# A change to a kernel

A Trainium2 kernel in raw Bass. Each change is traced through the code before it is run; then its result is given, and at the end why.

## The inputs

From the reference program:

~~~python
D_MODEL = 2048
BATCH = 1
SEQ = 256
DEPTH = 2
DEC_BATCH = 8
DEC_SEQ = 1
PAST_LEN = 2048
PAGE_SIZE = 128
MIX_WIDTH = D_MODEL
N_MEM = 256
MEM_HEADS = 4
MEM_HEAD_DIM = 128
MEM_WIDTH = MEM_HEADS * MEM_HEAD_DIM
TOK_WIDTH = MIX_WIDTH - MEM_WIDTH
FOX_HEAD_DIM = 128
FOX_HEADS = TOK_WIDTH // FOX_HEAD_DIM
RWKV_HEAD_DIM = 64
RWKV_HEADS = TOK_WIDTH // RWKV_HEAD_DIM
DECAY_LORA = 96
ICLR_LORA = 96
SHIFT_DIM = 3 * TOK_WIDTH + DECAY_LORA + ICLR_LORA
FOX_IN = 3 * TOK_WIDTH + FOX_HEADS + MEM_WIDTH + MIX_WIDTH
RWKV_IN = SHIFT_DIM + MEM_WIDTH + MIX_WIDTH
FOX_SPLITS = (TOK_WIDTH, 2 * TOK_WIDTH, 3 * TOK_WIDTH, 3 * TOK_WIDTH + FOX_HEADS, 3 * TOK_WIDTH + FOX_HEADS + MEM_WIDTH)
RWKV_SPLITS = (SHIFT_DIM, SHIFT_DIM + MEM_WIDTH)
SHIFT_SPLITS = (TOK_WIDTH, 2 * TOK_WIDTH, 3 * TOK_WIDTH, 3 * TOK_WIDTH + DECAY_LORA)
N_FOX_LAYERS = (DEPTH + 1) // 2
N_RWKV_LAYERS = DEPTH // 2
Q_BLOCK = 128
RMS_EPS = 1e-6
GN_EPS = 64e-5
NEG_INF = -1e30
~~~

The reference program's inputs, by name, type and shape:

~~~text
x_prompt: float32 [1, 256, 2048]
x_sample: float32 [8, 1, 2048]
cache_fox_k: float32 [1, 160, 128, 12, 128]
cache_fox_v: float32 [1, 160, 128, 12, 128]
cache_fox_logf: float32 [1, 160, 128, 12]
cache_mem_k: float32 [2, 8, 256, 4, 128]
cache_mem_v: float32 [2, 8, 256, 4, 128]
state_rwkv_wkv: float32 [1, 8, 24, 64, 64]
state_rwkv_shift: float32 [1, 8, 1, 4800]
page_table: int32 [8, 16]
mem_prompt: float32 [1, 256, 2048]
g_pre: float32 [2, 2048]
g_post: float32 [2, 2048]
g_mem: float32 [2, 2048]
w_mem: float32 [2, 2048, 1024]
w_o: float32 [2, 2048, 2048]
fox_w_in: float32 [1, 2048, 7180]
fox_b_f: float32 [1, 12]
rwkv_w_in: float32 [1, 2048, 7360]
rwkv_mu: float32 [1, 4800]
rwkv_w0: float32 [1, 1536]
rwkv_w_w2: float32 [1, 96, 1536]
rwkv_a0: float32 [1, 1536]
rwkv_w_a2: float32 [1, 96, 1536]
rwkv_k_k: float32 [1, 1536]
rwkv_k_a: float32 [1, 1536]
rwkv_r_k: float32 [1, 1536]
rwkv_ln_w: float32 [1, 1536]
rwkv_ln_b: float32 [1, 1536]
~~~

## The kernel

This version passes the check below. Parts that the changes do not touch are left out, as marked.

~~~python
from contextlib import ExitStack
import numpy as np
import concourse.bass as bass
from concourse import mybir
F32 = mybir.dt.float32
I32 = mybir.dt.int32
ALU = mybir.AluOpType
ACT = mybir.ActivationFunctionType
AX = mybir.AxisListType
P = 128
D = 2048
KT = D // P
NPR = 256
NS = 8
T = NPR + NS
# ... lines 16 to 24 left out
U = 256
# ... lines 26 to 33 left out
AR = 11930
# ... lines 35 to 70 left out
UNITS = [("wq", n, "q", 2 * n) for n in range(6)] + [("wqm0", n, "qm", 2 * n) for n in range(2)]
# ... lines 72 to 76 left out
    for name, unit, kind in (("wkv", 2 * n, "k"), ("wkv", 2 * n + 1, "v")):
# ... lines 78 to 99 left out
M_WO0 = 2 * len(UNITS)
UNITS += [("wo0", n, "wo", 2 * n) for n in range(8)]
M_OF = {(u[2], u[3] + t): 2 * n + t for n, u in enumerate(UNITS) for t in range(2)}
M_LORA, M_QM1, M_RKV, M_G1, M_WO1 = 88, 90, 94, 130, 146
# ... lines 104 to 109 stand in the diff
NPG = [NS if x == MS else PAGES for x in STREAMS]
KST = [sum(NPG[:n]) for n in range(N_STREAMS + 1)]
NK = KST[-1]
V_OVER = NK - KRING
K_FILLS, V_FILLS = NK // KRING, NK // VRING
# ... lines 115 to 125 left out
CST = [sum(NCH[:n]) for n in range(N_STREAMS + 1)]
# ... lines 127 to 157 left out
        for part in [(*x, n) for n in range(4)] if x[0] == "unit" else [x]:
# ... lines 159 to 162 left out
def trunk_step(nc, I, O):
    ctx = ExitStack()
    with ctx:
        def sb(name, shape, dt=F32):
            return ctx.enter_context(nc.sbuf_tensor(name, shape, dt))
        sems = {}
        def sem(name):
            if name not in sems:
                sems[name] = ctx.enter_context(nc.semaphore(name))
            return sems[name]
        xT = sb("xT", [P, KT, T])
        qT = xT
        hT = sb("hT", [P, KT, T])
        oT = sb("oT", [P, KT, T])
        gT = sb("gT", [P, KT, T])
        wring = sb("wring", [P, 2, KT * U])
# ... lines 179 to 189 left out
        arena = sb("arena", [P, AR])
# ... lines 191 to 203 left out
        psum = ctx.enter_context(nc.psum_tensor("psum", [P, 8, 512], F32))
# ... lines 205 to 226 left out
        S = r0.take(2, PAGES * FH)
# ... lines 228 to 263 left out
        sq0 = re.take(2, T)
        acc0, accg, accx, accxx, prx, inv2 = (re.take(T) for _ in range(6))
# ... lines 266 to 304 left out
        sq1, acc1 = sx[:, 0:2, :], sx[:, 2, :]
# ... lines 306 to 322 left out
        rw1 = Region(wring[:, :, :].rearrange("p a n -> p (a n)"), 2 * KT * U)
# ... lines 324 to 327 left out
        kpg = wring[:, :, :].rearrange("p a n -> p (a n)").rearrange("p (r n) -> p r n", r=NS)
        rl = Region(arena[:, late_at:late_at + 2048], 2048)
        qb1 = rl.take(3, MH * P)
        ov1 = rl.take(4 * P)
        rl2 = Region(arena[:, late2_at:late2_at + 2 * T], 2 * T)
        SM1 = rl2.take(2, 32)
        PM1 = rl2.take(96)
        mx1, dg1, ps1 = (rl2.take(32) for _ in range(3))
# ... lines 336 to 341 stand in the diff
        gpre = lambda l: gvec[:, 0, l, :]
        gpost = lambda l: gvec[:, 1, l, :]
        gmem = lambda l: gvec[:, 2, l, :]
        memv = gflat[:, 0:KT * NMEM].rearrange("p (k t) -> p k t", k=KT)
        memv0 = oT[:, :, 0:NMEM]
# ... lines 347 to 351 left out
            def do(self, ins):
                self.n += 1
                ins.then_inc(self.s, 1)
                self.eng.wait_ge(self.s, val(self.i, self.per, self.n))
# ... lines 356 to 361 left out
        near = nc.dram_tensor("near", (4, 8, BLK * BLK), F32, kind="Internal").ap()
        solvedU = nc.dram_tensor("solved_u", (4, 8, BLK * BLK), F32, kind="Internal").ap()
        solvedT = nc.dram_tensor("solved_t", (4, 8, BLK * BLK), F32, kind="Internal").ap()
        vcols = nc.dram_tensor("vcols", (2, NS, 64), F32, kind="Internal").ap()
        block = ctx.enter_context(nc.Block())
        @block.sync
        def _(sp):
            sp.dma_start(gvec[:, :, :, :].rearrange("p a l k -> p (a l k)"), I["gvec"]).then_inc(sem("vec_in"), 16)
            for c in range(4):
                sp.dma_start(xT[:, 4 * c:4 * c + 4, :], I["xT"][:, 4 * c:4 * c + 4, :]).then_inc(sem(f"x_quarter{c}"), 16)
                part = slice(4 * c * U, (4 * c + 4) * U)
                sp.dma_start(wring[:, 0, part], I["wq"][0][:, part]).then_inc(sem(f"w_quarter{c}"), 16)
            sp.dma_start(cst[:, :], I["consts"]).then_inc(sem("const_in"), 16)
            def unit(arr, index, slot, full="w_full"):
                dst = wring[:, slot, :]
                if isinstance(index, int):
                    src = arr[index]
                else:
# ... lines 380 to 385 stand in the diff
                    unit(I[name], index, u % 2, "w0_full")
                if u == 1:
                    sp.dma_start(gflat[:, 0:KT * NMEM], I["memT"].rearrange("p k t -> p (k t)")).then_inc(sem("mem_in"), 16)
                    sp.dma_start(bf[:, :], I["bf"]).then_inc(sem("vec_in2"), 16)
                    sp.dma_start(muL[:, :], I["muL"]).then_inc(sem("vec_in2"), 16)
                    sp.dma_start(lnv[:, :, :].rearrange("p a b -> p (a b)"), I["lnv"]).then_inc(sem("vec_in2"), 16)
                    sp.dma_start(shL[:, :, :], I["shL"]).then_inc(sem("vec_in2"), 16)
                if (kind, first) == ("wo", 2):
                    sp.wait_ge(sem("u_out"), 1)
# ... lines 395 to 397 left out
                    sp.dma_start(xT[:, :, :], I["xT"]).then_inc(sem("x_in2"), 16)
            sp.wait_ge(sem("p_done"), M_LORA - 2)
            for n in range(2):
                sp.dma_start(wring[:, 0, n * KT * LORA:(n + 1) * KT * LORA], I["wl"][n]).then_inc(sem("w_full0"), 16)
            sp.wait_ge(sem("p_done"), M_LORA)
            unit(I["wqm1"], 0, 1)
            def pair(index, name, dst, full):
# ... lines 405 to 409 left out
            sp.wait_ge(sem("p_done"), M_LORA + 2)
# ... lines 411 to 414 left out
            sp.wait_ge(sem("p_done"), M_QM1 + 4)
            sp.dma_start(masks, I["masks"]).then_inc(sem("masks_in"), 16)
# ... lines 417 to 429 left out
            def late_unit(v):
                sp.wait_ge(sem("p_done"), M_G1 - 3 if v == 0 else M_G1 if v < 3 else M_G1 + 2 * (v - 3) + 2)
                sp.dma_start(gunit[:, v % 3, :], I["wg1"][v] if v < 8 else I["wo1"][v - 8]).then_inc(sem(f"u_full{v % 3}"), 16)
# ... lines 433 to 444 left out
                    sp.wait_ge(sem("p_done"), M_RKV + 3 * (o + 2))
# ... lines 446 to 474 left out
            pool.wait_ge(sem("p_done"), 2)
# ... lines 476 to 492 left out
                    pool.wait_ge(sem("v_used"), n - VRING + 1)
# ... lines 494 to 502 left out
        def _(pe):
            mm = nc.tensor.matmul
            def tile(m, rhs, n):
# ... lines 506 to 510 left out
                if bank < 2:
                    pe.wait_ge(sem("p_free"), m + 1)
                for k in range(KT):
                    last = mm(psum[:, bank, 0:n], w[:, k, t * P:(t + 1) * P], rhs[:, k, 0:n], start=(k == 0), stop=(k == KT - 1))
                last.then_inc(sem("p_done"), 1)
            def half_tile(m, half, rhs, n):
                u, t, slot = m // 2, m % 2, m // 2 % 2
                if half == 0:
                    if t == 0:
                        pe.wait_ge(sem(f"w0_full{slot}"), 16 * (u // 2 + u % 2))
                    pe.wait_ge(sem("p_free"), m + 1)
# ... lines 522 to 524 left out
                if half:
                    last.then_inc(sem("p_done"), 1)
            def first_tiles():
                for c in range(4):
                    pe.wait_ge(sem(f"w_quarter{c}"), 16)
                    pe.wait_ge(sem("h_out"), c + 1)
                    for t in range(2):
# ... lines 532 to 534 left out
                        if c == 3:
                            last.then_inc(sem("p_done"), 1)
            def lora_tiles(after):
                pe.wait_ge(sem("w_full0"), 32)
                for t in range(2):
                    pe.wait_ge(sem("p_free"), M_LORA + t + 1)
                for k in range(KT):
                    if k % 4 == 0:
                        pe.wait_ge(sem("h_out"), after + k // 4 + 1)
                    for t in range(2):
                        m = M_LORA + t
                        w = wring[:, 0, t * KT * LORA:(t + 1) * KT * LORA].rearrange("p (k n) -> p k n", k=KT)
                        last = mm(psum[0:LORA, m % 2, 0:T], w[:, k, :], hT[:, k, :], start=(k == 0), stop=(k == KT - 1))
                        if k == KT - 1:
                            last.then_inc(sem("p_done"), 1)
            def memory_queries():
                for t in range(4):
# ... lines 552 to 554 left out
                    w = wring[:, slot, :].rearrange("p (k n) -> p k n", k=KT)
                    pe.wait_ge(sem("p_free"), m + 1)
                    for k in range(KT):
                        last = mm(psum[:, m % 2, 0:T], w[:, k, t % 2 * P:(t % 2 + 1) * P], hT[:, k, :], start=(k == 0), stop=(k == KT - 1))
                    last.then_inc(sem("p_done"), 1)
            def late_half(m, half):
                v, t = (m - M_G1) // 2, m % 2
                if half == 0:
                    if t == 0:
                        pe.wait_ge(sem(f"u_full{v % 3}"), 16 * (v // 3 + 1))
# ... lines 565 to 576 stand in the diff
                        pe.wait_ge(sem("n_sq"), k // 4 + 1)
                    last = mm(A[:, 0:n], ones, buf[:, k, 0:n], start=(k == 0), stop=(k == KT - 1))
                last.then_inc(sem("n_ss"), 1)
            def scores(o, keys, queries, causal):
# ... lines 581 to 623 left out
            def memory_rows(layer, h):
                pe.wait_ge(sem("p_free"), M_OF[f"m{layer}", MH + h] + 1 + 2)
                pe.wait_ge(sem(B_FREE["mr", layer, h][0]), B_FREE["mr", layer, h][1])
# ... lines 627 to 629 left out
            def value_rows(n):
                pe.wait_ge(sem("p_free"), M_OF["v", 2 * n + 1] + 1 + 2)
# ... lines 632 to 643 left out
            def step(name, *at):
                if name == "unit":
                    _, _, kind, first = UNITS[at[0]]
# ... lines 647 to 665 left out
                            pe.wait_ge(sem("p_free"), M_OF["m0", 3] + 1 + 2)
# ... lines 667 to 669 left out
                        pe.wait_ge(sem("p_free"), M_OF["k", h // 2 * 2 + 1] + 1 + 2)
                        scores(at[0], kvp[:, h % 2, 0:NPR], qT[:, h, 0:NPR], True)
                elif name == "T":
                    pe.wait_ge(sem(B_FREE["T", at[0]][0]), B_FREE["T", at[0]][1])
# ... lines 674 to 683 left out
            def spread_queries(n, c):
                x, nth = STREAMS[n], CST[n] + c
                pe.wait_ge(sem("qb_c"), nth)
                if nth < 2:
                    pe.wait_ge(sem("p_free"), M_OF["q", 4 * c + 3] + 1 + 2)
# ... lines 689 to 691 left out
                    pe.wait_ge(sem("p_free"), M_OF["qm", 3] + 1 + 2)
# ... lines 693 to 735 left out
                last.then_inc(sem("v_used"), 1)
# ... lines 737 to 742 left out
            def late_step(name, n):
                if name == "q":
                    nth = CST[-1] + n
# ... lines 746 to 761 left out
                elif name == "values":
# ... lines 763 to 772 left out
                    last.then_inc(sem("v_used"), 1)
# ... lines 774 to 778 left out
            for u in range(6):
                if u == 0:
# ... lines 781 to 783 left out
                    mm(A[:, 0:T], ones, oT[:, 4, 0:T], start=True, stop=True).then_inc(sem("n_ss"), 1)
# ... lines 785 to 805 left out
            pe.wait_ge(sem("p_free"), M_OF["q", 11] + 1 + 2)
            spread_queries(0, 2)
            for slot in range(SLOTS):
                done = V_ENDS.get(slot)
                if done is not None:
                    turn_outputs(*done)
                steps = SLOT_STEPS[slot]
                if done is not None and steps and steps[0][0] == "unit":
# ... lines 814 to 824 left out
                        denominators(n)
                for x in steps:
                    step(*x)
                for x in SPREAD_AT.get(slot, ()):
# ... lines 829 to 836 stand in the diff
            lora_tiles(8)
            memory_queries()
            def turn_of(o):
                fill, prepare, solve, late = (0 <= n < RP for n in (o + 2, o + 1, o, o - 1))
                b, a = o % 2, (o + 1) % 2
                w = runit[:, b, :].rearrange("p (k n) -> p k n", k=KT)
                def project_part(n):
                    if (o, n) in EARLY_AT:
                        late_half(M_G1 + EARLY_AT[o, n] // 2, EARLY_AT[o, n] % 2)
# ... lines 846 to 850 left out
                    if n % 4 == 0:
                        pe.wait_ge(sem("p_free"), m + 1)
# ... lines 853 to 857 left out
                    if n % 4 == 3:
                        last.then_inc(sem("p_done"), 1)
# ... lines 860 to 915 left out
                def level_d(n):
# ... lines 917 to 925 left out
                    for q in range(4):
                        x, at0, W = X[:, q // 2, :], (q % 2) * 256, Wsb[:, q * P:(q + 1) * P]
                        if n == 0:
                            U = TU16[:, q, P:2 * P]
# ... lines 930 to 986 left out
                if not prepare and fill:
                    heads = {0: "S0", 2: "T0 S1", 3: "O0", 4: "T1 S2", 5: "O1", 6: "T2 S3", 7: "O2", 8: "T3", 9: "O3"}
                    for n in range(12):
                        project_part(n)
                        for x in heads.get(n, "").split():
                            h = int(x[1])
                            nth = MH + FH + h
                            if x == "S0":
                                pe.wait_ge(sem("p_free"), M_QM1 + 4 + 2)
# ... lines 996 to 1041 left out
            pe.wait_ge(sem("lr_out"), 1)
            for o in range(-2, RP + 1):
                turn_of(o)
            for n in range(EARLY, 32):
# ... lines 1046 to 1053 stand in the diff
        def _(act):
            ac = nc.scalar.activation
            act.dma_start(wfb, I["wf"]).then_inc(sem("wf_in"), 16)
            act.sem_inc(sem("p_free"), 2)
            def tile_out(i, per, m, dst, n, func=ACT.Copy, scale=1.0, width=P, then=None):
                act.wait_ge(sem("p_done"), val(i, per, m + 1))
                ac(dst, psum[0:width, m % 2, 0:n], func, scale=scale).then_inc(sem("p_free"), 1)
            def dyn(buf, i, k):
                return buf[:, bass.ds(i + k, 1), :].rearrange("p a t -> p (a t)")
# ... lines 1063 to 1075 stand in the diff
                    act.wait_ge(sem("stored_mem"), 32)
                    act.wait_ge(sem("mr_t"), MH)
                act.wait_ge(sem("p_done"), m + 1)
                ac(kmT[:, n, :] if n < MH else mvT[:, n - MH, :], psum[:, m % 2, 0:NMEM], ACT.Copy).then_inc(sem("p_free"), 1)
                if n == 2 * MH - 1:
                    act.wait_ge(sem("p_free"), m + 1 + 2)
                    act.dma_start(O["mk"][layer], kmT[:, :, :].rearrange("p h t -> p (h t)")).then_inc(sem("stored_mem"), 16)
                    act.dma_start(O["mv"][layer], mvT.rearrange("p h t -> p (h t)")).then_inc(sem("stored_mem"), 16)
            def kv_tile(kind, m, n):
                j = n % 2
                if kind == "k" and j == 0:
# ... lines 1087 to 1089 left out
                b = 2 * (kind == "v") + j
                act.wait_ge(sem("p_done"), m + 1)
                ac(kvp[:, b, :], psum[:, m % 2, 0:T], ACT.Copy)
                ac((kS, vS)[kind == "v"][:, n, :], psum[:, m % 2, NPR:T], ACT.Copy).then_inc(sem("p_free"), 1)
                if j == 1:
                    act.wait_ge(sem("p_free"), m + 1 + 2)
# ... lines 1096 to 1104 left out
            def turned(o, causal, PTw):
                act.wait_ge(sem("at_t"), o + 1)
                act.wait_ge(sem("at_y"), o)
                if causal:
                    ac(PTw[:, 0, :], B[:, 0:NPR], ACT.Copy)
                    ac(PTw[:, 1, P:NPR], B[:, NPR + P:2 * NPR], ACT.Copy).then_inc(sem("at_pt"), 1)
                else:
                    ac(PTw[:, :, :].rearrange("p a t -> p (a t)"), B[:, :], ACT.Copy).then_inc(sem("at_pt"), 1)
            def weighed(o, dst):
                act.wait_ge(sem("at_y"), o + 1)
                ac(dst, Y[:, 0:NPR], ACT.Copy).then_inc(sem("at_o"), 1)
            def step(name, *at):
                if name == "unit":
                    _, _, kind, first = UNITS[at[0]]
                    for t in (at[1] // 2,) if at[1] % 2 else ():
# ... lines 1120 to 1124 left out
                        elif kind == "g":
                            if n == 0:
                                act.wait_ge(sem("p_done"), M_MEM1 + 1)
# ... lines 1128 to 1130 left out
                elif name == "f" and at[0] == 0:
                    act.wait_ge(sem("f_vec"), 1)
                    ac(ftmp, ftmp, ACT.Exp, scale=-1.0).then_inc(sem("f_act"), 1)
# ... lines 1134 to 1143 left out
                elif name == "mr":
                    layer, h = at
# ... lines 1146 to 1159 left out
            def queries_out(n, c):
                x, nth = STREAMS[n], CST[n] + c
# ... lines 1162 to 1172 left out
                    act.wait_ge(sem("v_used"), KST[n - 1])
# ... lines 1174 to 1180 left out
                act.wait_ge(sem("v_used"), KST[n] + (4 * part + 4 if mem else PAGES))
# ... lines 1182 to 1192 left out
            def late_step(name, n):
                if name == "q":
                    act.wait_ge(sem("qb_t"), CST[-1] + n + 1)
                    if n >= 3:
                        act.wait_ge(sem("k_used"), NK + n - 2)
                    ac(qb1[:, n % 3, :], Wp, ACT.Copy).then_inc(sem("qb_c"), 1)
# ... lines 1199 to 1201 left out
                elif name == "values":
                    act.wait_ge(sem("v_used"), NK + n + 1)
                    if n:
                        act.wait_ge(sem("ov_t"), OV_TURNS + n)
                    ac(ov1, Vp, ACT.Copy).then_inc(sem("ov_c"), 1)
                elif name == "out":
                    act.wait_ge(sem("ov_t"), OV_TURNS + n + 1)
                    src = Vp.rearrange("p (m c) -> p m c", m=4)[:, :, 0:100:33]
                    ac(o11[:, 4 * n:4 * n + 4, :], src, ACT.Copy).then_inc(sem("ov_c"), 1)
# ... lines 1211 to 1217 left out
            for u in range(6):
# ... lines 1219 to 1226 left out
                if u == 4:
                    queries_out(0, 1)
                    for nth, c in enumerate((1, 2, 0)):
                        act.wait_ge(sem("d_t"), nth + 1)
                        ac(DS.rearrange("p (n h) -> p h n", h=FH)[:, 4 * c:4 * c + 4, :],
                           (Wp, Xp, Vp)[c].rearrange("p (h n) -> p h n", h=4), ACT.Copy).then_inc(sem("lf_d"), 1)
            queries_out(0, 2)
            nth = 0
            for slot in range(SLOTS + 1):
                if slot in V_ENDS:
                    outputs_turned(*V_ENDS[slot], nth)
                    nth += 1
# ... lines 1239 to 1248 left out
                    queries_out(*x)
                if slot == MERGE_AT:
                    act.wait_ge(sem("mg_in"), 1)
                    ac(e1, e1, ACT.Exp)
# ... lines 1253 to 1259 stand in the diff
                act.wait_ge(sem("x_new"), c + 1)
                for k in range(4 * c, 4 * c + 4):
                    last = ac(hT[:, k, :], xT[:, k, :], ACT.Copy, scale=gpre(1)[:, k:k + 1])
                last.then_inc(sem("h_out"), 1)
# ... lines 1264 to 1269 left out
            ac(wlT[0:LORA, 1, :], sx[0:LORA, 1, :], ACT.Copy).then_inc(sem("lr_out"), 1)
            def turn_of(o):
# ... lines 1272 to 1279 left out
                def projected(t):
# ... lines 1281 to 1292 left out
                    act.wait_ge(sem("p_done"), m + 1)
                    ac(pb[:, t, 1:T + 1], psum[:, m % 2, 0:T], ACT.Copy)
                    ac(shout[:, 3 * (o + 2) + t, :], psum[:, m % 2, NPR - 1:T], ACT.Copy)
                    ac(pm[:, t, :], psum[:, m % 2, 0:T], ACT.Copy, scale=om[:, b, t:t + 1]).then_inc(sem("p_free"), 1)
                def level(n):
                    if solve:
                        act.wait_ge(sem("lv_w"), 3 * o + n + 1)
                        if n < 2:
                            ac(Wsb, Wp, ACT.Copy).then_inc(sem("ws_out"), 1)
                        else:
                            ac(Wsb[64:P, 0:256], Wp[64:P, 0:256], ACT.Copy).then_inc(sem("ws_out"), 1)
# ... lines 1304 to 1308 left out
                def right_side(c):
                    if solve:
                        act.wait_ge(sem("c_y"), 2 * o + c + 1)
                        ac(CT, (Y, Wp)[c][:, 0:P], ACT.Copy, scale=-1.0).then_inc(sem("ct_out"), 1)
                def right_turned(c):
                    if solve:
                        act.wait_ge(sem("c_t"), 2 * o + c + 1)
                        ac(Cn, Vp[:, c * 256:c * 256 + P], ACT.Copy).then_inc(sem("c_out"), 1)
# ... lines 1317 to 1324 left out
                if not prepare and fill:
                    own_share()
                    for x in "E0 T0 E1 p0 W0 T1 E2 W1 T2 E3 p1 W2 T3 W3 p2".split():
                        n = int(x[1])
                        nth = MH + FH + n
# ... lines 1330 to 1349 left out
                if prepare:
# ... lines 1351 to 1355 left out
                    ac(lw[:, NPR:T], lw[:, NPR:T], ACT.Exp, scale=-EXPM).then_inc(sem("ex_out"), 1)
# ... lines 1357 to 1371 left out
                if prepare:
                    act.wait_ge(sem("nm_zero"), 1)
                    act.wait_ge(sem("gm_out"), 4 * (o + 2))
                    for n in range(2):
# ... lines 1376 to 1378 left out
                        for s in range(0, P, 2 * m):
                            last = ac(NM[s:s + m, n, :, s + m:s + 2 * m], GM[s:s + m, a, :, s + m:s + 2 * m], ACT.Copy)
# ... lines 1381 to 1392 left out
            for n in range(EARLY, 32):
                if n % 2:
                    tile_out(None, 1, M_G1 + n // 2, gT[:, n // 2, :], T, func=ACT.Silu)
                if n in LATE:
# ... lines 1397 to 1403 stand in the diff
                act.dma_start(O["yT"][:, 4 * c * T:(4 * c + 4) * T], xT[:, 4 * c:4 * c + 4, :].rearrange("p k t -> p (k t)"))\
                    .then_inc(sem("stored_y"), 16)
            act.wait_ge(sem("stored_y"), 64)
            act.wait_ge(sem("stored_lf"), 16)
# ... lines 1408 to 1412 left out
        def _(dve):
            v_ = nc.vector
            tt, ts, stt = v_.tensor_tensor, v_.tensor_scalar, v_.scalar_tensor_tensor
# ... lines 1416 to 1420 left out
            def inverse_root(o, n, buf):
                dve.wait_ge(sem("n_ss"), o + 1)
                ts(buf[:, 0:n], A[:, 0:n], 1.0 / D, RMS_EPS, ALU.mult, ALU.add).then_inc(sem("n_ms"), 1)
# ... lines 1424 to 1429 left out
            def largest_score(o, causal, nm_):
# ... lines 1431 to 1442 left out
                ts(nm_, mxk, -1.0, None, ALU.mult).then_inc(sem("at_m"), 1)
# ... lines 1444 to 1450 left out
            def step(name, *at):
                if name == "f" and at[0] == 0:
# ... lines 1453 to 1459 left out
                    tt(fpT, fpT, ftmp, ALU.subtract).then_inc(sem("f_vec"), 1)
# ... lines 1461 to 1478 left out
                    dve.wait_ge(sem("p_free"), M_OF["v", FH - 1] + 1 + 2)
# ... lines 1480 to 1488 left out
                    dve.wait_ge(sem("p_free"), M_OF["g", 4 * c + 3] + 1 + 2)
# ... lines 1490 to 1542 left out
            def less_largest(n):
# ... lines 1544 to 1549 left out
                s3 = S[:, n % 2, :].rearrange("p (g h) -> p g h", h=FH)
# ... lines 1551 to 1564 left out
            def merge():
# ... lines 1566 to 1570 left out
                tt(e2, selfS, mall, ALU.subtract).then_inc(sem("mg_in"), 1)
# ... lines 1572 to 1586 left out
            def memory_samples():
# ... lines 1588 to 1598 left out
                dve.wait_ge(sem("k_used"), NK + NS)
# ... lines 1600 to 1602 left out
                ts(dg1[0:32, :], ident[0:32, 0:32], m121[0:32, 0:1], None, ALU.mult).then_inc(sem("sm_dg"), 1)
                dve.wait_ge(sem("sm_mb"), n + 1)
                tt(SM1, SM1, A[:, 256:288].unsqueeze(1).to_broadcast([P, 2, 32]), ALU.subtract).then_inc(sem("sm_sub"), 1)
                dve.wait_ge(sem("sm_e"), n + 1)
                v_.tensor_reduce(ps1, PM1[:, 0:64].rearrange("p (t c) -> p c t", t=2), AX.X, ALU.add).then_inc(sem("sm_ps"), 1)
# ... lines 1608 to 1610 left out
                ch.do(tt(oT[:, FH:KT, NPR:T], o11.rearrange("p m h -> p h m"), rden1.rearrange("p m h -> p h m"), ALU.mult))
            def gated(c):
                rows4 = slice(4 * c, 4 * c + 4)
                dve.wait_ge(sem("p_free"), M_G1 + 4 * c + 4 + 2)
                split = min(max(EARLY // 2, rows4.start), rows4.stop)
                for src, a, b in ((sg, rows4.start, split), (gT, split, rows4.stop)):
# ... lines 1617 to 1656 stand in the diff
            def residual(c, buf):
                rows4 = slice(4 * c, 4 * c + 4)
                ch.do(tt(oT[:, rows4, :], oT[:, rows4, :], buf.unsqueeze(1).to_broadcast([P, 4, T]), ALU.mult))
                return tt(xT[:, rows4, :], xT[:, rows4, :], oT[:, rows4, :], ALU.add)
            quad, total = oT[:, 0:4, :], oT[:, 4:8, :]
            for c in range(4):
                dve.wait_ge(sem(f"x_quarter{c}"), 16)
                x4 = xT[:, 4 * c:4 * c + 4, :]
                if c == 0:
                    ch.do(tt(total, x4, x4, ALU.mult))
                else:
                    ch.do(tt(quad, x4, x4, ALU.mult))
                    ch.do(tt(total, total, quad, ALU.add))
            ch.do(tt(total[:, 0:2, :], total[:, 0:2, :], total[:, 2:4, :], ALU.add))
            tt(total[:, 0, :], total[:, 0, :], total[:, 1, :], ALU.add).then_inc(sem("n_acc"), 1)
            inverse_root(0, T, rs)
            def queries_normed(n):
                m = M_OF["q", n]
                dve.wait_ge(sem("p_done"), m + 1)
                stt(qT[:, n, :], psum[:, m + 4 if 2 <= m < 4 else m % 2, 0:T], SCALE, rs, ALU.mult, ALU.mult).then_inc(sem("p_free"), 1)
# ... lines 1677 to 1695 left out
            tt(Fs, Fs, lfT, ALU.subtract).then_inc(sem("lf_fs"), 1)
# ... lines 1697 to 1706 left out
            dve.wait_ge(sem("p_done"), 12)
# ... lines 1708 to 1712 left out
            for slot in range(SLOTS):
                if FIRST <= slot < NK:
# ... lines 1715 to 1725 left out
                        largest(n)
                for x in SLOT_STEPS[slot]:
                    step(*x)
                if slot == MERGE_AT:
# ... lines 1730 to 1738 stand in the diff
            dve.wait_ge(sem("n_ms"), 3)
            dve.wait_ge(sem("n_ss"), 6)
            ch.do(tt(prx, inv2, B[:, 0:T], ALU.mult))
            ch.do(tt(prx, prx, Xp[:, 0:T], ALU.add))
# ... lines 1743 to 1746 left out
            ch.do(stt(prx, accx, 2.0, prx, ALU.mult, ALU.add))
            ch.do(ts(prx, prx, 0.0, 1.0 / D, ALU.max, ALU.mult))
            ch.do(ts(inv2, prx, RMS_EPS, None, ALU.add))
            v_.reciprocal(inv2, inv2).then_inc(sem("n_ms"), 1)
            ch.do(v_.memset(pb[:, :, 0:1], 0.0))
            def shift(x, rows_, p_, prev, mu, dst):
                p_ = p_[0:rows_, :]
                cur = p_[:, 1:T + 1]
                tt(df[0:rows_, 0:NPR], p_[:, 0:NPR], cur[:, 0:NPR], ALU.subtract)
                ch.do(tt(df[0:rows_, NPR:T], prev, cur[:, NPR:T], ALU.subtract))
# ... lines 1757 to 1759 left out
            for t in range(2):
                dve.wait_ge(sem("p_done"), M_LORA + t + 1)
                tt(pb[0:LORA, t, 1:T + 1], psum[0:LORA, (M_LORA + t) % 2, 0:T], inv2[0:LORA], ALU.mult).then_inc(sem("p_free"), 1)
            dve.wait_ge(sem("p_free"), M_LORA + 2 + 2)
# ... lines 1764 to 1767 left out
            for t in range(4):
                dve.wait_ge(sem("p_done"), M_QM1 + t + 1)
                stt(qT1[:, t, :], psum[:, (M_QM1 + t) % 2, 0:T], SCALE, inv2, ALU.mult, ALU.mult).then_inc(sem("p_free"), 1)
# ... lines 1771 to 1774 left out
            dve.wait_ge(sem("p_free"), M_QM1 + 4 + 2)
# ... lines 1776 to 1778 left out
            def turn_of(o):
# ... lines 1780 to 1787 left out
                s3 = x3(s0[:, a, :])
                zt = x3(Z[:, 0, :])
                def level(n):
                    dve.wait_ge(sem("lv_d"), 3 * o + n + 1)
                    x = X.rearrange("p b (q n) -> p (b q) n", q=2)
                    if n == 0:
                        tt(TU, TU16, x, ALU.subtract).then_inc(sem("tu_out"), 1)
                    else:
                        tt(TU[0:64, :, 0:64], TU[0:64, :, 0:64], x[0:64, :, 0:64], ALU.subtract)
                        tt(TU[:, :, P:2 * P], TU[:, :, P:2 * P], x[:, :, P:2 * P], ALU.subtract).then_inc(sem("tu_out"), 1)
# ... lines 1798 to 1800 left out
                    dve.wait_ge(sem("p_free"), M_RKV + 3 * (o + 1) + 3 + 2)
# ... lines 1802 to 1814 left out
                def decays():
# ... lines 1816 to 1818 left out
                    first = c3(cc[:, 0:NPR])[:, :, 0:64]
# ... lines 1820 to 1870 left out
                def normed():
# ... lines 1872 to 1874 left out
                    stt(oT[:, o - 1, :], yT, lnv[:, o - 1, 1:2], oT[:, o - 1, :], ALU.add, ALU.add).then_inc(sem("pair_done"), 1)
# ... lines 1876 to 1899 left out
                if prepare:
                    matrix(2)
                    matrix(3)
                    tt(zt, s3, bs(kk), ALU.mult).then_inc(sem("z_in"), 1)
# ... lines 1904 to 1909 left out
                    tt(s3, s3, zt, ALU.add).then_inc(sem("ss_out"), 1)
                    dve.wait_ge(sem("ss_out"), o + 2)
                    tt(zt, s3, bs(r), ALU.mult).then_inc(sem("z_in"), 1)
# ... lines 1913 to 1915 left out
                    v_.tensor_reduce(ys[:, a, :], x3(Z[:, 1, :]), AX.X, ALU.add).then_inc(sem("prepared"), 1)
# ... lines 1917 to 1919 left out
                if solve:
# ... lines 1921 to 1926 left out
                    ch.do(tt(ST, S0p, Xp[:, 256 + P:512], ALU.add))
                    stt(ST, ST, sc4[:, b, 3:4], blockones, ALU.mult, ALU.mult).then_inc(sem("st_out"), 1)
            dve.wait_ge(sem("masks_in"), 16)
            for o in range(-1, RP + 1):
# ... lines 1931 to 1940 stand in the diff
            dve.wait_ge(sem("n_rt"), 5)
            ch.do(v_.reciprocal(rs1, rs1))
            for c in range(4):
                residual(c, rs1).then_inc(sem("x_out"), 1)
_OUTS = {"yT": (P, KT * T), "mk": (2, P, MH * NMEM), "mv": (2, P, MH * NMEM), "fk": (P, FH * T), "fv": (P, FH * T),
         "lf": (FH, T), "sh": (P, SHT * 9), "wp": (RP, P, P), "ws": (RP, P, NS * 64)}
def kernel(**inputs):
# ... lines 1948 to 1952 left out
    def units(w, cols=U):
# ... lines 1954 to 2003 left out
    arrays, I, O = {}, {}, {}
    for n, a in A_.items():
        a = np.ascontiguousarray(a)
        arrays["in_" + n] = a
        I[n] = nc.dram_tensor("in_" + n, a.shape, mybir.dt.from_np(a.dtype), kind="ExternalInput").ap()
    for n, shape in _OUTS.items():
        O[n] = nc.dram_tensor("out_" + n, shape, F32, kind="ExternalOutput").ap()
# ... lines 2011 to 2028 left out
~~~

## The check

Each version is built for the chip and then run in the instruction-level simulator with its race detector on. The run must end, and the outputs must be finite and agree with the reference within bounds. A version can fail by a data race, a semaphore race, a deadlock, NaN or inf, wrong values, a read of memory that it has not written, or a refusal by the build. The simulator fills memory that was never written with NaN and refuses most reads of bytes that still belong to an earlier tile. The race detector takes semaphore waits and drains, with what follows from them, as order. Queue order serves between TensorE's matmuls and transposes, except in the row-tile case below; on another engine it does not order a compute instruction's write after an earlier compute instruction's read, whatever the distance. It also counts as data races, when nothing orders them, two engines on one PSUM bank and 32-partition quadrant, reads included; two matmuls from different row tiles of one tiling mode into one bank and quadrant; and two Pool instructions in which different Q7 cores both read or both write the same 16 partitions, the cores being counted from each operand's start partition. A wait on an engine's compute instruction covers its earlier compute instructions. Most reads of SBUF or PSUM bytes last written under another tensor's name are refused, padding included.

## Change 1, to the kernel above

~~~diff
--- before.py
+++ after.py
@@ -104,6 +104,15 @@
 U_LORA, U_QM1, U_G1, U_WO1 = 44, 46, 48, 56
 assert M_WO0 == 72 and 2 * len(UNITS) == M_LORA
 M_MEM1 = M_OF["m1", 7]
+TH = T // 2
+PLAIN0 = 2
+FEW = [(0, v) for v in range(PLAIN0, 8)] + [(1, v) for v in range(8)]
+FEW0 = 8 - PLAIN0
+Q1, Q2, Q6, Q4, Q5, Q7, Q3 = range(7)
+def tiles_in_turn(layer):
+    units = [(2 * v, 2 * v + 1) if layer == 0 and v < PLAIN0 else (2 * v + 1, 2 * v) for v in range(8)]
+    return [n for pair in units for n in pair]
+TILES = [tiles_in_turn(layer) for layer in range(2)]
 MS = NS
 STREAMS = (0, 1, 2, 3, 4, 5, 6, 7, MS)
 N_STREAMS = len(STREAMS)
@@ -336,6 +345,25 @@
         rden1, o11 = (rl2.take(NS, MH) for _ in range(2))
         m121 = rl2.take(1)
         gunit = kvr[:, 0:3 * KT * U].rearrange("p (r n) -> p r n", r=3)
+        wsum = wring[:, :, :].rearrange("p a (s k n) -> p a s k n", s=4, k=KT // 2)
+        tsum = hT[:, :, :].rearrange("p k t -> p (k t)").rearrange("p (s k t) -> p s k t", s=4, k=KT // 2)
+        u1, u2, u3, u4 = (arena[:, n * TH:(n + 1) * TH] for n in range(4))
+        def few_slot(i):
+            layer, v = FEW[i]
+            return (v - PLAIN0) % 3 if layer == 0 else (v + 8) % 3
+        def few_full(i):
+            layer, v = FEW[i]
+            return (sem(f"g_full{few_slot(i)}"), 16 * ((v - PLAIN0) // 3 + 1)) if layer == 0 else \
+                (sem(f"u_full{few_slot(i)}"), 16 * ((v + 8) // 3 + 1))
+        def few_weights(i):
+            w = gunit[:, few_slot(i), :].rearrange("p (k n) -> p k n", k=KT)
+            lo, hi = w[:, 0:KT // 2, :], w[:, KT // 2:KT, :]
+            return lo[:, :, 0:P], hi[:, :, 0:P], lo[:, :, P:U], hi[:, :, P:U]
+        def few_inputs():
+            lo, hi = gT[:, 0:KT // 2, :], gT[:, KT // 2:KT, :]
+            return lo[:, :, 0:TH], lo[:, :, TH:T], hi[:, :, 0:TH], hi[:, :, TH:T]
+        def few_bank(i, q):
+            return psum[:, 2 + 3 * (i % 2) + q // 3, q % 3 * TH:(q % 3 + 1) * TH]
         LATE = {n + EARLY: ("q", n) for n in range(NS)}
         LATE.update({21: ("max", 0), 22: ("spread", 0), 23: ("values", 0), 24: ("den", 0), 25: ("out", 0), 27: ("values", 1),
                      29: ("out", 1)})
@@ -380,6 +408,13 @@
                     src = arr[bass.ds(index, 1)].rearrange("a p n -> (a p) n")
                 sp.dma_start(dst[:, 0:src.shape[1]], src).then_inc(sem(f"{full}{slot}"), 16)
             for u, (name, index, kind, first) in enumerate(UNITS):
+                if kind == "wo" and index >= PLAIN0:
+                    sp.wait_ge(sem("v_used"), NK)
+                    if index >= PLAIN0 + 3:
+                        sp.wait_ge(sem("p_done"), M_WO0 + 2 * (index - 3) + 2)
+                    slot = (index - PLAIN0) % 3
+                    sp.dma_start(gunit[:, slot, :], I[name][index]).then_inc(sem(f"g_full{slot}"), 16)
+                    continue
                 if u >= 2:
                     sp.wait_ge(sem("p_done"), 2 * u - 2)
                 if u:
@@ -565,12 +600,37 @@
                     pe.wait_ge(sem("p_free"), m + 1)
                 w = gunit[:, v % 3, :].rearrange("p (k n) -> p k n", k=KT)
                 for k in range(8 * half, 8 * half + 8):
-                    if m == M_WO1 and k % 4 == 0:
-                        pe.wait_ge(sem("u_out"), 2 + k // 4)
-                    last = mm(psum[:, m % 2, 0:T], w[:, k, t * P:(t + 1) * P], (hT if m < M_WO1 else gT)[:, k, :],
+                    last = mm(psum[:, m % 2, 0:T], w[:, k, t * P:(t + 1) * P], hT[:, k, :],
                               start=(k == 0), stop=(k == KT - 1))
                 if half:
                     last.then_inc(sem("p_done"), 1)
+            def few_products(i):
+                layer, v = FEW[i]
+                a11, a12, a21, a22 = few_weights(i)
+                b11, b12, b21, b22 = few_inputs()
+                s1, s2, s3, s4 = (wsum[:, i % 2, n, :, :] for n in range(4))
+                t1, t2, t3, t4 = (tsum[:, n, :, :] for n in range(4))
+                pe.wait_ge(*few_full(i))
+                if i >= 2:
+                    pe.wait_ge(sem("y_out"), 2 * (i - 1))
+                def product(q, w, x):
+                    for k in range(KT // 2):
+                        last = mm(few_bank(i, q), w[:, k, :], x[:, k, :], start=(k == 0), stop=(k == KT // 2 - 1))
+                    return last
+                if i == FEW0:
+                    pe.wait_ge(sem("u_out"), 3)
+                product(Q1, a11, b11)
+                if i == FEW0:
+                    pe.wait_ge(sem("u_out"), 5)
+                product(Q2, a12, b21)
+                pe.wait_ge(sem("t_sum"), 4 * (layer + 1))
+                product(Q4, a22, t4)
+                pe.wait_ge(sem("w_sum"), 4 * i + 3)
+                product(Q6, s2, t2).then_inc(sem("few_y"), 1)
+                product(Q5, s1, t1)
+                product(Q7, s3, t3).then_inc(sem("few_y"), 1)
+                pe.wait_ge(sem("w_sum"), 4 * i + 4)
+                product(Q3, s4, b22).then_inc(sem("p_done"), 2)
             def sum_squares(o, buf, n):
                 for k in range(KT):
                     if k % 4 == 0:
@@ -829,8 +889,10 @@
                     spread_queries(*x)
             turn_outputs(*V_ENDS[SLOTS])
             pe.wait_ge(sem("u_out"), 1)
-            for m in range(M_WO0, M_WO0 + 16):
+            for m in range(M_WO0, M_WO0 + 2 * PLAIN0):
                 tile(m, gT, T)
+            for i in range(FEW0):
+                few_products(i)
             for n, (out, total) in enumerate(((Xp, accxx), (A, acc0), (B, accg), (Wp, accx))):
                 pe.wait_ge(sem("n_acc"), n + 2)
                 mm(out[:, 0:T], ones, total, start=True, stop=True).then_inc(sem("n_ss"), 1)
@@ -1046,8 +1108,8 @@
                 late_half(M_G1 + n // 2, n % 2)
                 if n in LATE:
                     late_step(*LATE[n])
-            for n in range(32):
-                late_half(M_WO1 + n // 2, n % 2)
+            for i in range(FEW0, FEW0 + 8):
+                few_products(i)
             pe.wait_ge(sem("n_acc"), 6)
             mm(A[:, 0:T], ones, acc1, start=True, stop=True).then_inc(sem("n_ss"), 1)
         @block.scalar
@@ -1063,13 +1125,21 @@
             def root(o, buf):
                 act.wait_ge(sem("n_ms"), o + 1)
                 ac(buf, buf, ACT.Sqrt).then_inc(sem("n_rt"), 1)
-            def output_tile(layer, m, n):
-                sq, nth = (sq0, sq1)[layer], 16 * layer + n
-                act.wait_ge(sem("p_done"), m + 1)
-                ac(oT[:, n, :], psum[:, m % 2, 0:T], ACT.Copy, scale=gpost(layer)[:, n:n + 1])
-                if n >= 2:
+            def output_tile(layer, j):
+                sq, nth, n = (sq0, sq1)[layer], 16 * layer + j, TILES[layer][j]
+                if layer == 0 and j < 2 * PLAIN0:
+                    m = M_WO0 + j
+                    act.wait_ge(sem("p_done"), m + 1)
+                    ac(oT[:, n, :], psum[:, m % 2, 0:T], ACT.Copy, scale=gpost(layer)[:, n:n + 1])
+                    if j >= 2:
+                        act.wait_ge(sem("sq_used"), nth - 1)
+                    ac(sq[:, j % 2, :], psum[:, m % 2, 0:T], ACT.Square).then_inc(sem("p_free"), 1)
+                    return
+                act.wait_ge(sem("y_out"), j - 2 * PLAIN0 + 1 if layer == 0 else 2 * FEW0 + j + 1)
+                if j >= 2:
                     act.wait_ge(sem("sq_used"), nth - 1)
-                ac(sq[:, n % 2, :], psum[:, m % 2, 0:T], ACT.Square).then_inc(sem("p_free"), 1)
+                ac(sq[:, j % 2, :], oT[:, n, :], ACT.Square)
+                ac(oT[:, n, :], oT[:, n, :], ACT.Copy, scale=gpost(layer)[:, n:n + 1]).then_inc(sem("p_free"), 1)
             def memory_tile(layer, m, n):
                 if layer and n == 0:
                     act.wait_ge(sem("at_s"), MH)
@@ -1253,7 +1323,7 @@
                     ac(e2, e2, ACT.Exp).then_inc(sem("mg_e"), 1)
             act.wait_ge(sem("u_out"), 1)
             for n in range(16):
-                output_tile(0, M_WO0 + n, n)
+                output_tile(0, n)
             act.wait_ge(sem("n_ms"), 3)
             ac(rsx, inv2, ACT.Sqrt).then_inc(sem("n_rt"), 1)
             for c in range(4):
@@ -1397,7 +1467,7 @@
                     late_step(*LATE[n])
             act.wait_ge(sem("u_out"), 5)
             for n in range(16):
-                output_tile(1, M_WO1 + n, n)
+                output_tile(1, n)
             root(4, rs1)
             for c in range(4):
                 act.wait_ge(sem("x_out"), c + 1)
@@ -1617,40 +1687,91 @@
                     if a < b:
                         last = tt(gT[:, a:b, :], oT[:, a:b, :], src[:, a:b, :], ALU.mult)
                 last.then_inc(sem("u_out"), 1)
-            def output_sums(layer, n):
-                nth = 16 * layer + n
+            def input_sums(layer, part):
+                b11, b12, b21, b22 = few_inputs()
+                t1, t2, t3, t4 = (tsum[:, n, :, :] for n in range(4))
+                done = lambda n: dve.wait_ge(sem("t_sum"), 4 * layer + n)
+                if part == 0:
+                    tt(t1, b12, b11, ALU.subtract).then_inc(sem("t_sum"), 1)
+                    return
+                done(1)
+                tt(t2, b22, t1, ALU.subtract).then_inc(sem("t_sum"), 1)
+                done(2)
+                tt(t4, b21, t2, ALU.subtract).then_inc(sem("t_sum"), 1)
+                tt(t3, b22, b12, ALU.subtract).then_inc(sem("t_sum"), 1)
+            def weight_sums(i):
+                layer, v = FEW[i]
+                a11, a12, a21, a22 = few_weights(i)
+                s1, s2, s3, s4 = (wsum[:, i % 2, n, :, :] for n in range(4))
+                dve.wait_ge(*few_full(i))
+                if layer == 0 or v >= 2:
+                    dve.wait_ge(sem("p_done"), (M_WO0, M_WO1)[layer] + 2 * (v - 1))
+                tt(s1, a21, a22, ALU.add).then_inc(sem("w_sum"), 1)
+                tt(s3, a11, a21, ALU.subtract).then_inc(sem("w_sum"), 1)
+                dve.wait_ge(sem("w_sum"), 4 * i + 1)
+                tt(s2, s1, a11, ALU.subtract).then_inc(sem("w_sum"), 1)
+                dve.wait_ge(sem("w_sum"), 4 * i + 3)
+                tt(s4, a12, s2, ALU.subtract).then_inc(sem("w_sum"), 1)
+            def joined(i):
+                layer, v = FEW[i]
+                y0, y1 = oT[:, 2 * v, :], oT[:, 2 * v + 1, :]
+                q = lambda n: few_bank(i, n)
+                dve.wait_ge(sem("few_y"), 2 * i + 1)
+                ch.do(v_.tensor_copy(u1, q(Q1)))
+                ch.do(tt(u2, u1, q(Q6), ALU.add))
+                tt(y0[:, 0:TH], u1, q(Q2), ALU.add)
+                dve.wait_ge(sem("few_y"), 2 * i + 2)
+                ch.do(tt(u3, u2, q(Q7), ALU.add))
+                tt(y1[:, 0:TH], u3, q(Q4), ALU.add)
+                tt(y1[:, TH:T], u3, q(Q5), ALU.add).then_inc(sem("y_out"), 1)
+                ch.do(tt(u4, u2, q(Q5), ALU.add))
+                dve.wait_ge(sem("p_done"), (M_WO0, M_WO1)[layer] + 2 * v + 2)
+                tt(y0[:, TH:T], u4, q(Q3), ALU.add).then_inc(sem("y_out"), 1)
+            def few_units(layer):
+                first = PLAIN0 if layer == 0 else 0
+                for v in range(first, 8):
+                    i = FEW.index((layer, v))
+                    if v < 7:
+                        weight_sums(i + 1)
+                    for j in (2 * v - 2, 2 * v - 1) if v else ():
+                        output_sums(layer, j)
+                    joined(i)
+                for j in (14, 15):
+                    output_sums(layer, j)
+            def output_sums(layer, j):
+                nth, n = 16 * layer + j, TILES[layer][j]
                 if layer == 0:
                     x = xT[:, n, :]
-                    if n == 0:
+                    if j == 0:
                         ch.do(tt(accxx, x, x, ALU.mult))
                     else:
                         ch.do(tt(prx, x, x, ALU.mult))
                         last = tt(accxx, accxx, prx, ALU.add)
-                        if n == 15:
+                        if j == 15:
                             last.then_inc(sem("n_acc"), 1)
                         else:
                             ch.do(last)
-                dve.wait_ge(sem("p_free"), (M_WO0, M_WO1)[layer] + n + 1 + 2)
-                s, total = (sq0, sq1)[layer][:, n % 2, :], (acc0, acc1)[layer]
-                last = v_.tensor_copy(total, s) if n == 0 else tt(total, total, s, ALU.add)
+                dve.wait_ge(sem("p_free"), (M_WO0, M_WO1)[layer] + j + 1 + 2)
+                s, total = (sq0, sq1)[layer][:, j % 2, :], (acc0, acc1)[layer]
+                last = v_.tensor_copy(total, s) if j == 0 else tt(total, total, s, ALU.add)
                 if layer:
                     last.then_inc(sem("sq_used"), 1)
                     dve.wait_ge(sem("sq_used"), nth + 1)
                     return
-                if n == 15:
+                if j == 15:
                     last.then_inc(sem("n_acc"), 1)
                 g = gsq[:, n:n + 1]
-                last = ts(accg, s, g, None, ALU.mult) if n == 0 else stt(accg, s, g, accg, ALU.mult, ALU.add)
+                last = ts(accg, s, g, None, ALU.mult) if j == 0 else stt(accg, s, g, accg, ALU.mult, ALU.add)
                 last.then_inc(sem("sq_used"), 1)
                 dve.wait_ge(sem("sq_used"), nth + 1)
-                if n == 15:
+                if j == 15:
                     dve.sem_inc(sem("n_acc"), 1)
-                if n == 0:
+                if j == 0:
                     ch.do(tt(accx, xT[:, n, :], oT[:, n, :], ALU.mult))
                 else:
                     ch.do(tt(prx, xT[:, n, :], oT[:, n, :], ALU.mult))
                     last = tt(accx, accx, prx, ALU.add)
-                    if n == 15:
+                    if j == 15:
                         last.then_inc(sem("n_acc"), 1)
                     else:
                         ch.do(last)
@@ -1730,9 +1851,14 @@
                     merge()
             memory_outputs()
             tt(gT[:, FH:KT, NPR:T], oT[:, FH:KT, NPR:T], gT[:, FH:KT, NPR:T], ALU.mult).then_inc(sem("u_out"), 1)
+            dve.wait_ge(sem("u_out"), 1)
+            input_sums(0, 0)
+            input_sums(0, 1)
+            weight_sums(0)
             dve.wait_ge(sem("x_in2"), 16)
-            for n in range(16):
-                output_sums(0, n)
+            for j in range(2 * PLAIN0 - 2):
+                output_sums(0, j)
+            few_units(0)
             dve.wait_ge(sem("n_ss"), 4)
             ch.do(ts(inv2, A[:, 0:T], 1.0 / D, RMS_EPS, ALU.mult, ALU.add))
             v_.reciprocal(inv2, inv2).then_inc(sem("n_ms"), 1)
@@ -1931,10 +2057,16 @@
                 turn_of(o)
             dve.wait_ge(sem("pair_done"), RP)
             memory_samples()
-            for c in range(4):
-                gated(c)
-            for n in range(16):
-                output_sums(1, n)
+            weight_sums(FEW0)
+            gated(0)
+            gated(1)
+            dve.wait_ge(sem("u_out"), 3)
+            input_sums(1, 0)
+            gated(2)
+            gated(3)
+            dve.wait_ge(sem("u_out"), 5)
+            input_sums(1, 1)
+            few_units(1)
             dve.sem_inc(sem("n_acc"), 1)
             dve.wait_ge(sem("n_ss"), 7)
             ts(rs1, A[:, 0:T], 1.0 / D, RMS_EPS, ALU.mult, ALU.add).then_inc(sem("n_ms"), 1)
~~~

### Trace

1. The hunks in order.
- Constants: TH = 132, PLAIN0 = 2, FEW has 14 entries (6 for layer 0, 8 for layer 1), FEW0 = 6. TILES swaps each pair's order for the new units.
- Views: wsum on wring, tsum on hT, u1 to u4 on arena[0:528], and few_bank on PSUM banks 2 to 7.
- SP: "wo" units 2 to 7 go to gunit (kvr) on g_full0..2, behind v_used and p_done.
- PE: late_half loses its u_out wait. few_products is added, with few_y, p_done += 2, w_sum and t_sum.
- PE: layer 0 runs 4 plain tiles and then 6 units. Layer 1 runs 8 units.
- ACT: output_tile reads oT after y_out, writes sq, and rescales oT in place. Its call sites change.
- DVE: input_sums, weight_sums, joined, few_units and a reordered output_sums.
- DVE main line: calls around u_out in both layers. gated is split in two, with input_sums(1, 0) in the middle.

2. Is the algebra right? s1 = a21+a22, s2 = s1-a11, s3 = a11-a21, s4 = a12-s2. t1 = b12-b11, t2 = b22-t1, t3 = b22-b12, t4 = b21-t2. The code forms y0 left = Q1+Q2 and y0 right = Q1+Q6+Q5+Q3. It forms y1 left = Q1+Q6+Q7+Q4 and y1 right = Q1+Q6+Q7+Q5. Expanding gives a11b11+a12b21 and its three companions, because t4 carries the sign that makes "+Q4" correct. The shapes agree: 4096 = 4·8·128 for wsum and 4224 = 4·8·132 for tsum.

3. Do the banks collide? For even i, Q1, Q2 and Q6 sit in bank 2 at columns 0, 132 and 264. Q4, Q5 and Q7 are in bank 3, and Q3 is in bank 4. PE issues Q1, Q2, Q4, Q6 (few_y), Q5, Q7 (few_y), Q3 (p_done). Bank 2 is finished at the first few_y and bank 3 at the second. joined reads them in that order and reads Q3 only after p_done. Unit i+1 uses banks 5 to 7. Unit i+2 waits `y_out` for 2(i+1), which is unit i joined. Groups in one bank are opened one after another, so a cleared written-bit belongs only to a finished group. No conflict here.

4. Counts on p_done. Four plain tiles bring 72 to 76, then v = 2 gives 78 and v = 7 gives 88 = M_LORA. weight_sums(0) waits for 74, so wring slot 0 is free of wo unit 0. weight_sums(1) waits for 76 and weight_sums(2) for 78. The SP refill of index 5 waits for 72+4+2 = 78, which is v = 2 finished. DVE's reads of that slot are covered because Q3 waited `w_sum` 4i+4. wl enters wring slot 0 at 86, after i = 4, and wqm1 enters slot 1 at 88, after i = 5. These balance. The other residents of kvr and arena during this phase are in left-out lines.

5. ACT's output_tile, layer 0, j = 4: n = TILES[0][4] = 5. The wait is y_out >= 1, and the first y_out increment of unit v = 2 follows both halves of y1 = oT[:, 5, :], so the tile is right. After it the lines are:
`ac(sq[:, j % 2, :], oT[:, n, :], ACT.Square)`
`ac(oT[:, n, :], oT[:, n, :], ACT.Copy, scale=...).then_inc(sem("p_free"), 1)`
The first reads oT row 5 and carries no increment. The second writes the same row on the same queue. Is there a wait between them? None is printed and the two lines are adjacent. The check states that, on an engine other than TensorE, queue order does not order a write after an earlier read. The sq_used wait stands before the Square and so cannot cover it. The old code had both ACTIVATEs read PSUM and write separate buffers, so the pair is new. This is an unordered read and write of oT[:, 5, :], and it recurs for j = 5 to 15 and for all 16 tiles of layer 1.

6. output_sums on DVE. For j = 4 it waits p_free >= 72+4+1+2, which the in-place Copy supplies, so sq and the scaled oT row are both ready. few_units(0) at v = 2 first sums j = 2, 3 (plain tiles) and then joins i = 0. At v = 3 it takes j = 4, 5, which unit 2 has already supplied. At the end it takes j = 14, 15. PE for unit i+2 waits for joined(i), and joined(i+1) waits for PE unit i+1, so no cycle appears.

7. hT as tsum in layer 0: DVE writes it after memory_outputs and its own u_out wait. The g tiles were awaited through p_free up to `M_OF["g", 4 * c + 3] + 1 + 2`, though the loop over c is partly left out. ACT's next writes to hT wait on x_new, after the layer's sums. Nothing is found there.

8. hT as tsum in layer 1. The DVE order is memory_samples, weight_sums(6), gated(0), gated(1), wait u_out 3, input_sums(1, 0). The last writes t1 = tsum[:, 0], which is hT rows 0 to 3. Which PE reads of hT are finished by then?
- gated(1) waits p_free >= M_G1 + 10, so G1 tiles 0 to 7 are drained.
- weight_sums(6) waits u_full2 >= 48. late_unit(8) had waited p_done >= M_G1 + 12, so tiles 0 to 11 are done.
- memory_samples needs ("out", 1), which PE issues after half 29, so tile 14 may be covered, its exact waits being left out.
- Tile 15 is halves 30 and 31. It reads hT[:, 0:8, :] in half 30 and comes after the last late step. Its p_free is awaited only by gated(3), which follows input_sums(1, 0).

So the DVE write of hT rows 0 to 3 has no printed order against PE's read for tile 15. This is a second race, and it would also allow wrong values. It lies later in the program than step 5.

9. DVE's write-after-read on u1 to u4. u1 is last read by the y0 left add, and the `ch.do` for u3 then waits on a later DVE instruction, so the next unit's u1 write is covered. u4 is last read by the final y_out add, which the next unit's first `ch.do` covers before u4 is rewritten. In layer 1, joined overwrites oT only after `dve.wait_ge(sem("u_out"), 5)`, which covers gated's reads. weight_sums(6) writes wring after memory_samples has waited k_used NK + NS, so the late key pages there are finished.

10. Operand rules. joined's adds take one PSUM input each and the other from the arena, and u1 is a plain copy, so no instruction has two PSUM inputs. The matmul increment of 2 on p_done is unusual: the Trainium skill's overview gives compute semaphores an increment of 1. No printed code shows a refusal of 2, so this stays a small build risk.

11. Weighing. The numbers and counts of the seven-product scheme hold. Met first is the ACT Square read followed by the ACT in-place Copy of the same oT row, with no wait, at the first new unit of layer 0. It exists on every schedule. The unordered hT write against G1 tile 15 comes later and points the same way. The forecast is a data race.

Verdict before the run: it fails with a data race (chance of passing: 5 in 100).

### Result

The version failed with a data race.

~~~text
RaceCondition: Single-core race (core 0)
WRITE(hT) without proper synchronization with prior op READ(hT) which is PE instruction #4497, but this WRITE is only synchronized with PE instructions through #4496.
Prior Instruction I-10088 :  PE Matmult wait:S[p_free]>=146 out=[dt.float32@psum_set+512:[[4096, 128], [1, 264]]] in=[dt.float32@hT_set:[[4224, 128], [1, 264]], dt.float32@kvr_set+4224:[[12864, 128], [1, 128]]] start_tensor_calc=True stop_tensor_calc=False tile_size=(128, 128) tile_position=(0, 0) 
Current Instruction I-16973 : DVE TensorTensor wait:S[u_out]>=3 out=[dt.float32@hT_set:[[4224, 128], [1, 1056]]] in=[dt.float32@gT_set+132:[[4224, 128], [264, 8], [1, 132]], dt.float32@gT_set:[[4224, 128], [264, 8], [1, 132]]] op=AluOpType.subtract  update:S[t_sum]++1
~~~

## Trying a fix

Step 8 found this fault. PE #4497, waiting `p_free` >= 146, is half 30's first matmul for G1 tile 15; the DVE write of t1 holds only `u_out` >= 3. A repair can supply `p_done` >= M_WO1 before `input_sums(1, 0)`. The unfenced ACT pair of step 5 is mended too.

~~~diff
--- before.py
+++ after.py
@@ -1139,5 +1139,6 @@
                 if j >= 2:
                     act.wait_ge(sem("sq_used"), nth - 1)
-                ac(sq[:, j % 2, :], oT[:, n, :], ACT.Square)
+                ac(sq[:, j % 2, :], oT[:, n, :], ACT.Square).then_inc(sem("sq_read"), 1)
+                act.wait_ge(sem("sq_read"), j - 2 * PLAIN0 + 1 if layer == 0 else 2 * FEW0 + j + 1)
                 ac(oT[:, n, :], oT[:, n, :], ACT.Copy, scale=gpost(layer)[:, n:n + 1]).then_inc(sem("p_free"), 1)
             def memory_tile(layer, m, n):
@@ -2062,4 +2063,5 @@
             gated(1)
             dve.wait_ge(sem("u_out"), 3)
+            dve.wait_ge(sem("p_done"), M_WO1)
             input_sums(1, 0)
             gated(2)
~~~

Tile 15 raises `p_done` to 146 = M_WO1, so every matmul that reads hT precedes the sums. PE and ACT reach that tile without `u_out`, and the late steps feeding `memory_samples` lie behind, so no deadlock is expected. The ACT count runs 1 to 12, then 13 to 28. Risks are one more semaphore and a layer 1 conflict in arena, sx or PSUM that the first race hid, since their owners stand in left-out lines. Chance of passing: 80 in 100.

The patched version passed the check.

The run confirms the `p_done` wait, and no count deadlocked; no chip ran it. "holds only `u_out` >= 3" is too narrow: earlier waits ordered the write through #4496. That wait cures the fault. It also holds t1 behind half 31, which reads only `hT[:, 8:16, :]`, and it holds gated(2), which touches no hT, until tile 15 ends. By the printed waits, putting `input_sums(1, 0)` behind gated(3) would also serve, because the `p_free` wait of gated(3) follows tile 15's `p_done`; this was not run. The `sq_read` fence, never tested alone, adds order that no message asked for; layer 0's pairs had run unreported.

## Why change 1 failed

The message gives the rule: a write needs a wait that covers the other engine's earlier reads. Before the change no printed line wrote hT after the G1 projection, since the layer 1 output tiles read gT, so its last reader needed no guard. The Trainium skill's overview calls unsynchronised access by independent engines a real hazard; a chip could compute tile 15 from overwritten hT (not run).

The trace in hindsight. The forecast was right, but it ranked a wrong cause first. Step 8 decided the matter.

Step 11 is false in "Met first is the ACT Square read": the report names PE against DVE on hT in layer 1, and layer 0's Square and Copy come earlier without a report. Step 5 is therefore not borne out in "This is an unordered read and write of oT[:, 5, :]" as a failure of this check. The printed code does not show why, and the patched version fences the pair, so its pass decides nothing there. The chip's view is not settled.

Step 10's doubt about adding 2 to `p_done` is settled for build and simulator. Steps 4, 7 and 8 leaned on left-out lines.

To carry over. When another engine reuses as scratch the bytes that a matmul stream reads, find the last matmul that reads those bytes. Then find a wait before the first write to them that is met only once that matmul has completed, directly or through another engine's count. A wait that can be met before that matmul completes does not cover it.
